# A change to a kernel

A Trainium2 kernel in raw Bass. Each change is traced through the code before it is run; then its result is given, and at the end why.

## The inputs

From the reference program:

~~~python
D_MODEL = 1024
BATCH = 1
SEQ = 256
DEPTH = 2
N_MIXERS = 2
SSM_EXPAND = 2
D_INNER = SSM_EXPAND * D_MODEL
HEAD_DIM = 64
N_SSM_HEADS = D_INNER // HEAD_DIM
N_GROUPS = 4
HEADS_PER_GROUP = N_SSM_HEADS // N_GROUPS
D_STATE = 128
SSM_CONV = 4
CONV_DIM = D_INNER + 2 * N_GROUPS * D_STATE
IN_PROJ_DIM = 2 * D_INNER + 2 * N_GROUPS * D_STATE + N_SSM_HEADS
CHUNK = 128
CF_KERNEL = 31
N_MEM = 256
XA_HEADS = 4
XA_HEAD_DIM = D_MODEL // XA_HEADS
D_FF = 2816
FFN_CONV = 3
EPS = 1e-6
_first_inputs = first_inputs
_narrow_inputs = first_inputs
PLE_DIM = 256
D_FF_2 = 4 * D_MODEL
NORM_EPS = 1e-6
ROPE_THETA = 500000.0
ROPE_FRACTION = 4
Q_BLOCK = 128
SB_HEADS = 8
SB_HEAD_DIM = 64
DIFF_HEADS = 4
DIFF_HEAD_DIM = 64
DIFF_V_DIM = 2 * DIFF_HEAD_DIM
SB_WIDTH = SB_HEADS * SB_HEAD_DIM
DIFF_QK_WIDTH = DIFF_HEADS * 2 * DIFF_HEAD_DIM
DIFF_V_WIDTH = DIFF_HEADS * DIFF_V_DIM
EVEN_IN_WIDTH = 3 * SB_WIDTH + 2 * DIFF_QK_WIDTH + DIFF_V_WIDTH
MOBA_HEADS = 16
MOBA_BLOCK = 256
def setup_inputs(seed=0):
    out = dict(first_inputs(seed))
    for name, value in second_inputs(seed + 1).items():
        if name != "x":
            out[name + "_2"] = value
    for name, value in third_inputs(seed + 2).items():
        if name != "x":
            out[name + "_3"] = value
    return out
def setup_inputs(seed=0):
    import zlib
    import numpy as np
    out = dict(_drawn_inputs(seed))
    spreads = {}
    factors = {'diff_lam_q1_2': 3.185,
     'diff_lam_k1_2': 2.752,
     'diff_lam_q2_2': 4.681,
     'diff_lam_k2_2': 3.238,
     'ple_norm_2': 2.827,
     'attn_norm_w_3': 4.043,
     'hg_lower_bound_3': 3.491,
     'hg_out_norm_w_3': 5.549,
     'mla_q_norm_w_3': 8.0,
     'mla_kv_norm_w_3': 8.0,
     'ffn_norm_w_3': 3.725,
     'router_group_b_3': 31.192,
     'router_expert_b_3': 8.0,
     'final_norm_w_3': 7.839}
    for name, (base, spread) in spreads.items():
        noise = np.random.default_rng([zlib.crc32(name.encode()), seed]).standard_normal(out[name].shape)
        drawn = base * np.exp(spread * noise) if base else spread * noise
        out[name] = __import__('jax').numpy.asarray(drawn.astype(out[name].dtype))
    for name, factor in factors.items():
        out[name] = (out[name] * factor).astype(out[name].dtype)
    return out
~~~

## The kernel

This version passes the check below. Parts that the changes do not touch are left out, as marked.

~~~python
import math
from contextlib import ExitStack
import numpy as np
import concourse.bass as bass
from concourse import mybir
F32 = mybir.dt.float32
I32 = mybir.dt.int32
ACT = mybir.ActivationFunctionType
ALU = mybir.AluOpType
AX = mybir.AxisListType
P = 128
T = 256
D = 1024
DC = D // P
# ... lines 15 to 29 left out
LINEARS = [
# ... lines 31 to 33 left out
    ("pw1", 8, 8, 1), ("pw2", 8, 4, 1),
    ("xa_k1", 8, 4, 1), ("xa_v1", 8, 4, 1), ("xa_q1", 8, 4, 1), ("xa_o1", 8, 4, 1),
# ... lines 36 to 52 left out
ORDER += whole("pw1") + [("xa_k1", 2), ("xa_k1", 3), ("xa_v1", 0), ("proj0", 0), ("proj0", 1), ("xa_v1", 1), ("proj0", 2), ("proj0", 3)]
ORDER += whole("pw2") + [("xa_v1", 2)]
ORDER += [("xa_q1", 0), ("xa_q1", 1), ("xa_q1", 2), ("xa_v1", 3), ("xa_q1", 3)] + whole("xa_o1")
# ... lines 56 to 97 left out
for _name, _n in [
# ... lines 99 to 102 left out
    ("attn3", 8), ("hg_lb", 16), ("hg_on", 1), ("mla_qn", 3), ("mla_kn", 2), ("ffn3", 8), ("final3", 8),
# ... lines 104 to 108 left out
CON = {"ident": 0, "ones": 128, "upto": 256, "from": 384, "cmask": 512, "iota": 896, "eps": 960, "order": 961, "late": 969, "share": 1033}
# ... lines 110 to 125 left out
        self.eng, self.sem, self.n = eng, sem, 0
# ... lines 127 to 129 left out
    def wait(self):
        self.eng.wait_ge(self.sem, self.n)
# ... lines 132 to 145 left out
rank_mm fits_ready moe_out htok_mm htok_ready gsel_ready gwsel_ready gather_mm xc_ready spread_mm spread_ready
# ... lines 147 to 149 left out
sq_pair sq_sum pre_stat pre_std xg_ready h_ready x_final
mem1_ready swept_conv swept_gate conv_mm conv_out
part_done second_in second_std hn_gate block_ready""".split()
def program(nc, io):
    with ExitStack() as ctx:
# ... lines 155 to 158 left out
        H = sb("normed_residual", [P, DC, T])
# ... lines 160 to 162 left out
        CT = sb("constants", [P, NCON])
# ... lines 164 to 169 left out
        PB = [ctx.enter_context(nc.psum_tensor(f"bank{b}", [P, 512], F32)) for b in range(8)]
        sem = {n: ctx.enter_context(nc.semaphore(n)) for n in SEMS}
# ... lines 172 to 175 left out
        ones = CT[:, CON["ones"]:CON["ones"] + P]
# ... lines 177 to 192 left out
        ht = lambda t: H[:, t, :]
# ... lines 194 to 227 left out
        def sweep_step_pe(pe, pairs, src, kc, first=0, last=7, arrival=True):
            for name, p in pairs:
                b, u = bank_of(name, p), unit_of(name, p, 0)
                if kc == first:
# ... lines 232 to 235 left out
                for m in range(2):
                    mm = nc.tensor.matmul(PB[b][:, m * T:m * T + T], W[:, u % SLOTS, kc, m * P:m * P + P], src(kc),
                                          start=(kc == first and m == 0), stop=(kc == last), skip_group_check=True)
                if kc == last:
                    mm.then_inc(sem["unit_used"], 1)
        PRE = {name: n for n, name in enumerate((
            "b1_0_in", "gate", "b1_0_mix", "xa_in0", "xa_out0", "ff_in0", "ff_out0", "b1_1_in", "b1_1_mix", "xa_in1", "xa_out1", "ff_in1",
            "ff_out1", "b2_0_in", "mlp0", "ple0", "b2_1_in", "mlp1", "ple1", "b3_in", "ffn3", "final3"))}
        GAIN = {name: n for n, name in enumerate(("b1_0_in", "xa_in0", "ff_in0", "b1_1_in", "xa_in1", "ff_in1", "b2_0_in", "mlp0", "ple0",
                                                  "b2_1_in", "mlp1", "ple1", "b3_in", "ffn3", "final3"))}
# ... lines 246 to 251 left out
        SUMS = {}
        for name in PRE:
            if name not in DIRECT:
                SUMS[name] = len(SUMS) + (name == "ffn3")
        LAST_DIRECT = tuple(n for n in PRE if "_out" in n or "_mix" in n or n == "ffn3")
        def sums_pool(eng, own, name, base=SQ):
            at = SQ_AT[name]
            for p in range(1, 3 if name in LAST_DIRECT else 4):
# ... lines 260 to 263 left out
                if name != "ffn3" or p < 2:
                    own(ins)
            if name != "ffn3":
                own.wait()
                ins = nc.gpsimd.tensor_tensor(A[:, base, :], A[:, base, :], A[:, base + 1, :], ALU.add)
            ins.then_inc(sem["sq_sum"], 1)
        def pre_stats_pe(pe, norm, second=None):
            pe.wait_ge(sem["sq_sum"], SUMS[norm] + 1)
            mm = nc.tensor.matmul(STAT, ones, A[:, SQ, :], start=True, stop=True)
# ... lines 273 to 275 left out
        def sweep_pe(pe, norm, pairs, stats_after, second=None):
            for kc in range(8):
                pe.wait_ge(sem["xg_ready"], 4 * GAIN[norm] + kc // 2 + 1)
                sweep_step_pe(pe, pairs, xgt, kc)
                if kc == stats_after:
                    pre_stats_pe(pe, norm, second)
# ... lines 282 to 299 left out
        def rstd_dve(dve, own, norm):
# ... lines 301 to 305 left out
            for k in range(2):
                nc.vector.tensor_tensor(H[:, 4 * k:4 * k + 4, :], XG[:, 4 * k:4 * k + 4, :],
# ... lines 308 to 321 left out
        def norm_pe(pe, name):
            i, n, at = NORM[name]
            for t in range(n):
                pe.wait_ge(sem["sq_ready"], at + t + 1)
                mm = nc.tensor.matmul(STAT, ones, squared(n, t), start=(t == 0), stop=(t == n - 1))
# ... lines 327 to 429 left out
        def weights_dve(dve, own, a0, comps, causal, lam=None):
# ... lines 431 to 455 left out
        def attend_dve(dve, own, heads, a0, b0, comps, causal, scale, lam=None):
# ... lines 457 to 628 left out
        def ssm_pe(pe):
# ... lines 630 to 643 left out
            for c in range(2):
                for k in range(DC):
                    mm = nc.tensor.matmul(DTP[:, c, :], H[:, k, c * P:c * P + P], WDT[:, k, :], start=(k == 0),
# ... lines 647 to 654 left out
            nc.tensor.matmul(PB[5][:, 64:96], ones, DTA[:, 0, :], start=True, stop=True)
# ... lines 656 to 849 left out
        def ssm_pool(pool, own):
# ... lines 851 to 887 left out
            ins.then_inc(sem["sq_sum"], 1)
# ... lines 889 to 911 left out
        def post_stats_pe(pe, name, p0, p1):
            if p0 == 0 and name in SUMS:
                pe.wait_ge(sem["sq_sum"], SUMS[name] + 1)
            for p in range(p0, p1):
                if p in (1, 2) and name in SUMS:
                    continue
                pe.wait_ge(sem["sq_pair"], SQ_AT[name] + p + 1)
                for t in ((0,) if p == 0 and name in SUMS else (2 * p, 2 * p + 1)):
                    mm = nc.tensor.matmul(STAT, ones, A[:, SQ + t, :], start=(t == 0), stop=(t == DC - 1))
# ... lines 921 to 938 left out
        def post_act(act, name, lin, bias=None, first=0, stop=4):
            for p in range(first, stop):
# ... lines 941 to 958 left out
        def post_dve(dve, own, name, lin, norm, gain, factor=None):
# ... lines 960 to 977 left out
        def ssm_out_pe(pe):
            for p in range(4):
                for m in range(2):
                    half_pe(pe, "ssm_out", p, m, tiles(Z),
                            ready=(lambda e, kc: e.wait_ge(sem["gate_gain"], kc // 2 + 1)) if p == 0 else None)
                    if p == 0 and m == 1:
                        pe.wait_ge(sem["sq_sum"], SUMS["gate"] + 1)
                        for t in range(2):
                            mm = nc.tensor.matmul(PB[6][:, 0:T], ones, A[:, SQ2 + t, :], start=(t == 0), stop=(t == 1))
# ... lines 987 to 1014 left out
        def xattn_pool(pool, own, l):
            if l:
                sums_pool(pool, own, "xa_in1")
            else:
                sums_pool(pool, own, "xa_out0")
        def conf_pool(pool, own):
            sums_pool(pool, own, "b1_1_in")
# ... lines 1022 to 1026 left out
        XA_PAIRS = {0: (("xa_q0", 0), ("xa_q0", 1), ("xa_v0", 0), ("xa_q0", 2), ("xa_v0", 1), ("xa_q0", 3), ("xa_v0", 2),
                        ("xa_v0", 3)),
                    1: (("xa_q1", 2), ("xa_v1", 3), ("xa_q1", 3))}
# ... lines 1030 to 1049 left out
                if a:
                    pe.wait_ge(sem["pts_ready"], a)
                transpose_pe(flat(SM + 2 * (a % 4), 2), PB[6], False).then_inc(sem["pt_mm"], 1)
            if s in XA_PV[l]:
                h = XA_PV[l].index(s)
                a = a0 + h
                pe.wait_ge(sem["pts_ready"], a + 1)
                wait_evac(pe, f"xa_v{l}", h)
                if a:
                    pe.wait_ge(sem["o_evac"], a)
                v = flat(XV[l], 8).rearrange("p (m n) -> p m n", m=2)
                pt = flat(PTS + 2 * (a % 2), 2)
                for d in range(2):
                    for m in range(2):
                        mm = nc.tensor.matmul(PB[7][:, d * T:d * T + T], v[:, m, (2 * h + d) * P:(2 * h + d) * P + P],
                                              pt[:, m * T:m * T + T], start=(m == 0), stop=(m == 1))
                mm.then_inc(sem["o_mm"], 1)
        def xattn_pe(pe, l):
            if l == 0:
                memory_pe(pe, "xa_k0", 1)
                memory_pe(pe, "xa_k0", 2)
# ... lines 1071 to 1077 stand in the diff
                if name.startswith("xa_v"):
                    memory_half_pe(pe, name, p, s % 2)
                else:
                    half_pe(pe, name, p, s % 2, ht, ready=h_after(f"xa_in{l}"))
                xattn_slot_pe(pe, l, s)
            for kc in range(8):
                pe.wait_ge(sem["o_evac"], XA_A0[l] + kc // 2 + 1)
                sweep_step_pe(pe, whole(f"xa_o{l}"), tiles(XO), kc)
                xattn_slot_pe(pe, l, n + kc)
            post_fill_pe(pe, f"xa_out{l}", 0)
        def memory_copy_act(act, name, p):
            l = int(name[-1])
            dst = token_pair(XV[l], p, D) if name.startswith("xa_v") else A[:, XK[l] + 2 * p:XK[l] + 2 * p + 2, :]
            copy_pair_act(act, name, p, dst)
        def xattn_act(act, own, l):
            if l == 0:
                memory_copy_act(act, "xa_k0", 0)
                squares_act(act, "xa_in0", x_after("b1_0_mix"))
                memory_copy_act(act, "xa_k0", 1)
                std_act(act, "xa_in0")
                memory_copy_act(act, "xa_k0", 2)
                memory_copy_act(act, "xa_k0", 3)
            else:
                squares_act(act, "xa_in1", x_after("b1_1_mix"))
                std_act(act, "xa_in1")
# ... lines 1103 to 1124 left out
        def xattn_dve(dve, own, l):
            rstd_dve(dve, own, f"xa_in{l}")
            if l:
                for p in range(2):
                    scaled_dve(dve, "xa_q1", p, A[:, XQ + 2 * p:XQ + 2 * p + 2, :])
# ... lines 1130 to 1136 left out
            post_dve(dve, own, f"xa_out{l}", f"xa_o{l}", f"ff_in{l}", g1(l, 4))
        FF, UG, UV = 0, 22, 26
# ... lines 1139 to 1196 left out
        def ffn_block_pe(pe, l, n):
# ... lines 1198 to 1200 left out
            if name == "ffn_in":
                first, last, src, at, mix = True, True, H, 0, h_mixed
            else:
                first, last, src, at, mix = g == 0, g == 2, A, FF + 8 * g, lambda k: ffn_mixed(l, g, k)
            pe.wait_ge(arrived[u % SLOTS], 16 * (u // SLOTS + 1))
            if first and q >= 2:
# ... lines 1207 to 1209 left out
            seventh_pe(b0[:, 0:128], w[:, 0:c, lo], src[:, at:at + c, lo], c, first, last)
# ... lines 1211 to 1215 left out
            seventh_pe(b1[:, 0:128], w[:, c:2 * c, hi], mix(3), c, first, last)
# ... lines 1217 to 1259 left out
            own.wait()
            own(nc.vector.tensor_tensor(late, half.unsqueeze(1).broadcast_to([P, 2, P]),
                                        b1[:, 128:384].rearrange("p (n t) -> p n t", n=2), ALU.add))
            own.wait()
            nc.vector.tensor_tensor(out[:, 1, :].rearrange("p (n t) -> p n t", n=2),
                                    late[:, 1].unsqueeze(1).broadcast_to([P, 2, P]),
                                    b1[:, 0:256].rearrange("p (n t) -> p n t", n=2), ALU.add)
            nc.vector.tensor_tensor(out[:, 0, hi], late[:, 0], b0[:, 384:512], ALU.add).then_inc(sem["block_ready"], 1)
        CB0 = {0: 12, 1: 35}
        def branch(base, q):
            return lambda j: A[:, base + 2 * (q % 2) + j, :]
        def swept_tile(p):
            return A[:, SWEPT + 2 * p:SWEPT + 2 * p + 2, :]
        def conv_source(name, p):
            return swept_tile(p) if p < 2 else bank(bank_of(name, p))
        def wait_conv(eng, l, p):
            if p < 2:
                eng.wait_ge(sem["swept_conv"], 3 * l + p + 3)
            else:
                wait_evac(eng, f"ffn_in{l}", p)
# ... lines 1280 to 1286 stand in the diff
            for p in range(2, 22):
                if p in IN_PAIRS:
                    n = IN_PAIRS.index(p)
                    if l and n == 1:
                        pe.wait_ge(sem["exp_out"], 1)
                    ffn_block_pe(pe, l, n)
                else:
                    for m in range(2):
                        half_pe(pe, name, p, m, ht, ready=h_after(f"ff_in{l}") if p == 2 else None)
            for n in range(len(IN_PAIRS), len(FFN_UNITS)):
                ffn_block_pe(pe, l, n)
            for p in range(FFN_OUT_WHOLE, 4):
                for m in range(2):
                    half_pe(pe, out, p, m, tiles(FF))
                    if p == 3 and m == 0:
                        post_stats_pe(pe, f"ff_out{l}", 0, 3)
            post_fill_pe(pe, f"ff_out{l}", 3)
        def ffn_act(act, own, l):
            name = f"ffn_in{l}"
            squares_act(act, f"ff_in{l}", x_after(f"xa_out{l}"))
            std_act(act, f"ff_in{l}")
# ... lines 1308 to 1339 left out
            post_act(act, f"ff_out{l}", f"ffn_out{l}", first=3)
# ... lines 1341 to 1346 left out
        def ffn_taps_dve(dve, own, l, p):
            name, q, first = f"ffn_in{l}", p // 2, branch(UV if p % 2 else UG, p // 2)
# ... lines 1349 to 1352 left out
            for s in range(1, 3):
                for j in range(2):
                    d = first(j)
# ... lines 1356 to 1363 left out
        def ffn_dve(dve, own, l):
# ... lines 1365 to 1371 left out
            rstd_dve(dve, own, f"ff_in{l}")
            for p in range(2):
                scaled_dve(dve, name, p, swept_tile(p))
            dve.wait_ge(sem["h_ready"], 2 * GAIN[f"ff_in{l}"] + 2)
            mix_first_dve(own, H, 0, 4, h_mixed)
            mix_across_dve(H, 0, 4, h_mixed)
            mix_rest_dve(own, H, 0, 4, h_mixed)
# ... lines 1379 to 1419 left out
            if l == 0:
                post_dve(dve, own, "ff_out0", "ffn_out0", "b1_1_in", g1(1, 0))
            else:
                post_dve(dve, own, "ff_out1", "ffn_out1", "b2_0_in", lambda t: vec("attn2", t))
        def ffn_pool(pool, own, l):
            sums_pool(pool, own, f"ff_in{l}")
# ... lines 1426 to 1428 left out
            for q in range(11):
                pool.wait_ge(sem["sg_ready"], 11 * l + q + 1)
                wait_conv(pool, l, 2 * q + 1)
                nc.gpsimd.tensor_tensor(A[:, FF + 2 * q:FF + 2 * q + 2, :], A[:, UG + 2 * (q % 2):UG + 2 * (q % 2) + 2, :],
                                        A[:, UV + 2 * (q % 2):UV + 2 * (q % 2) + 2, :], ALU.mult).then_inc(sem["ff_ready"], 1)
            sums_pool(pool, own, f"ff_out{l}")
        CIN, CV, SIG, SWEPT1 = 0, 8, 16, 84
        cvt = tiles(CV)
        MEAN = A[:, 20, :]
        DVE_TILES = ((2, 3), (6, 7))
        POOL_TILES = ((0, 1), (4,))
        PE_TILE = 5
        TAP_BANK = {2: PB[4][:, 0:T], 3: PB[4][:, T:512], 6: PB[5][:, 0:T], 7: PB[5][:, T:512]}
        TAPS, PRODS, CPROD = CF_K - 1, 4, 22
        def diag(k):
            return A[:, 32 + k // 2, k % 2 * P:k % 2 * P + P]
        def pw1_swept(p):
            return A[:, SWEPT1 + 2 * p:SWEPT1 + 2 * p + 2, :]
        def wait_glu(eng, q):
            if q == 0:
                eng.wait_ge(sem["swept_conv"], 5)
# ... lines 1450 to 1456 stand in the diff
            memory_pe(pe, "xa_k1", 2)
            wait_glu(pe, 2)
            pe.wait_ge(sem["conv_base"], CB0[1])
            for k in range(CF_K):
                mm = nc.tensor.matmul(PB[6][:, k:T], diag(CF_K - 1 - k), A[:, CIN + PE_TILE, 0:T - k], start=(k == 0),
                                      stop=(k == CF_K - 1))
            mm.then_inc(sem["mean_mm"], 1)
            memory_pe(pe, "xa_k1", 3)
            memory_pe(pe, "xa_v1", 0)
            for n, t in enumerate((5, 2, 3, 0, 1, 6, 7, 4)):
                if n in (5, 7):
                    proj_pe(pe, 0, n // 7)
                if t == PE_TILE:
                    pe.wait_ge(sem["cv_base"], 5)
                elif t in TAP_BANK:
                    pe.wait_ge(sem["cv_ready"], 1 if t in DVE_TILES[0] else 2)
                else:
                    pe.wait_ge(sem["conv_out"], TAPS if t in POOL_TILES[0] else 2 * TAPS)
                mm = nc.tensor.matmul(PB[7][:, T:512], ones, cvt(t), start=(n == 0), stop=(n == 7))
            mm.then_inc(sem["mean_mm"], 1)
            memory_pe(pe, "xa_v1", 1)
# ... lines 1478 to 1487 left out
        def conf_act(act, own):
            squares_act(act, "b1_1_in", x_after("ff_out0"))
            std_act(act, "b1_1_in")
            for q in range(4):
                if q == 0:
                    wait_evac(act, "pw1", 0)
                    src = pw1_swept(0)
                else:
                    b = wait_pair(act, "pw1", 2 * q)
# ... lines 1497 to 1530 left out
        def glu_dve(dve, q):
            if q == 0:
                dve.wait_ge(sem["swept_gate"], 1)
                wait_evac(dve, "pw1", 1)
                src = pw1_swept(1)
            else:
                wait_evac(dve, "pw1", 2 * q)
                b = wait_pair(dve, "pw1", 2 * q + 1)
# ... lines 1539 to 1585 left out
        def conf_dve(dve, own):
            rstd_dve(dve, own, "b1_1_in")
            for p in range(2):
                scaled_dve(dve, "pw1", p, pw1_swept(p))
# ... lines 1590 to 1604 left out
            post_dve(dve, own, "b1_1_mix", "pw2", "xa_in1", g1(1, 2))
# ... lines 1606 to 1621 left out
        def rot_dve(dve, own, r, name, p, pair):
            wait_evac(dve, name, p)
            partner_dve(dve, own, r, pair, A[:, RS + 2 * (r % 2):RS + 2 * (r % 2) + 2, :], PARTNER2)
        def rot_pool(pool, own, r, name, p, pair):
            wait_evac(pool, name, p)
            c = A[:, QC + 2 * (r % 2):QC + 2 * (r % 2) + 2, :]
            own(nc.gpsimd.tensor_tensor(c, pair, COS[:, :].unsqueeze(1).broadcast_to([P, 2, T]), ALU.mult))
            own.wait()
            pool.wait_ge(sem["rs_ready"], r + 1)
            nc.gpsimd.tensor_tensor(pair, c, A[:, RS + 2 * (r % 2):RS + 2 * (r % 2) + 2, :],
# ... lines 1632 to 1640 left out
        def stick_tail_pe(pe, j):
# ... lines 1642 to 1644 left out
            nc.tensor.matmul(o[:, P:T], ones, s[:, T:384], start=False, stop=True)
# ... lines 1646 to 1686 left out
        EVEN = [(n, p) for p in range(2) for n in ("ab_bq", "ab_bk", "ab_bv")] + \
# ... lines 1688 to 1700 left out
        def even_pair(i):
            name, p = EVEN[i]
            tokens = name in ("ab_av", "ab_bv")
            return name, p, tokens
        def even_slot_pe(pe, s):
# ... lines 1706 to 1742 left out
            if s in HEADNORM:
                n = HEADNORM.index(s)
                pe.wait_ge(sem["hn_sq"], n + 1)
                nc.tensor.matmul(PB[6][:, :], ones, flat(SQ + 2 * n, 2), start=True, stop=True).then_inc(sem["hn_stat"], 1)
            if s in STICK_RS:
                stick_tail_pe(pe, STICK_RS.index(s))
            seven = s in DIFF_PV or s in STICK_SO[1::2]
            if seven:
                if before(DIFF_PV, s):
                    pe.wait_ge(sem["o_evac"], B0["diff"] + before(DIFF_PV, s))
                if before(STICK_SO, s):
                    pe.wait_ge(sem["so_evac"], before(STICK_SO, s) // 2 * 2)
            if s in DIFF_PV:
                h = DIFF_PV.index(s)
                b = B0["diff"] + h
                pe.wait_ge(sem["pts_ready"], b + 1)
                if h % 2 == 0:
                    wait_evac(pe, "ab_bv", h // 2)
                pt = flat(PTS + 2 * (b % 2), 2)
                nc.tensor.matmul(PB[7][:, 0:T], v[:, 0, h * P:h * P + P], pt[:, 0:T], start=True, stop=False)
                nc.tensor.matmul(PB[7][:, P:T], v[:, 1, h * P:h * P + P], pt[:, T:T + P], start=False,
                                 stop=True).then_inc(sem["o_mm"], 1)
            if s in STICK_SO[1::2]:
                j = STICK_SO.index(s) - 1
                if j % 4 == 0:
# ... lines 1768 to 1774 stand in the diff
            half_pe(pe, "ab_bv", 0, 1, ht, True)
            for s in range(18):
                name, p, tokens = even_pair(3 + s // 2)
                half_pe(pe, name, p, s % 2, ht, tokens)
                even_slot_pe(pe, s)
            for i, kc in enumerate(OUT_ORDER):
                if kc >= 4:
                    pe.wait_ge(sem["hn_out"], (kc - 4) // 2 + 1)
                else:
                    pe.wait_ge(sem["so_evac"], 2 * kc + 2)
                sweep_step_pe(pe, whole("ab_out"), tiles(EO), kc, OUT_ORDER[0], OUT_ORDER[-1])
                even_slot_pe(pe, 18 + i)
        def even_slot_act(act, own, s):
            if s in DIFF_T:
                pts_act(act, B0["diff"] + DIFF_T.index(s), PB[6], True)
            if s in DIFF_PV:
                h = DIFF_PV.index(s)
                o_act(act, B0["diff"] + h, A[:, EO + 4 + h, :], PB[7][:, 0:T])
                if h % 2:
                    q = h // 2
                    act.wait_ge(sem["o_evac"], B0["diff"] + h + 1)
# ... lines 1796 to 1822 left out
        def even_act(act, own):
            squares_act(act, "b2_0_in", x_after("ff_out1"))
            std_act(act, "b2_0_in")
# ... lines 1826 to 1861 left out
        def even_dve(dve, own):
            rstd_dve(dve, own, "b2_0_in")
# ... lines 1864 to 1876 left out
        def even_pool(pool, own):
            pool.wait_ge(sem["sincos"], 2)
            load_pool(pool, flat(48, 3), io["strict"])
            sums_pool(pool, own, "b2_0_in")
            for r, (name, p, pair) in enumerate(even_rot):
                rot_pool(pool, own, r, name, p, pair)
# ... lines 1883 to 1930 left out
        def moba_pe(pe):
            sweep_pe(pe, "b2_1_in", [("mb_q", 0), ("mb_k", 0)], 4)
# ... lines 1933 to 1984 left out
        def moba_pool(pool, own):
            for r, (name, p, pair) in enumerate(moba_rot):
                rot_pool(pool, own, R0 + r, name, p, pair)
# ... lines 1988 to 2053 left out
        def block_pe(pe, l, k):
            u, q, first, last = block_unit(l, k), block_pair(k), opens(k), closes(k)
            w = W[:, u % SLOTS]
            b0, b1 = PB[4 + 2 * (q % 2)], PB[5 + 2 * (q % 2)]
            if k < FF1_BLOCKS:
                src, mix_of, base = H, mixed_h, 0
# ... lines 2060 to 2063 left out
            if first and q >= 2:
# ... lines 2065 to 2067 left out
            product_pe(b0[:, 0:128], w[:, 0:4, lo], src[:, base:base + 4, lo], first, last)
# ... lines 2069 to 2073 left out
            product_pe(b1[:, 0:128], w[:, 4:8, hi], mix_of(3), first, last)
# ... lines 2075 to 2116 left out
        def mlp_pe(pe, l):
            sweep_pe(pe, f"mlp{l}", whole(f"ff1_{l}")[0:MLP_SWEEP], 4)
# ... lines 2119 to 2143 left out
        def mlp_dve(dve, own, l):
# ... lines 2145 to 2152 left out
            mix_early_dve(own, H, 0, mixed_h)
            mix_late_dve(own, H, 0, mixed_h)
# ... lines 2155 to 2183 left out
        def ple_pe(pe, l):
            sweep_pe(pe, f"ple{l}", whole(f"gate{l}")[0:2], 2)
# ... lines 2186 to 2270 left out
        def second_stats_pe(pe):
            pe.wait_ge(sem["sq_sum"], SUMS["b3_in"] + 2)
            for t in range(2):
                mm = nc.tensor.matmul(PB[6][:, 0:T], ones, A[:, SQ3 + t, :], start=(t == 0), stop=(t == 1))
            return mm
        def second_sums_pool(pool, own):
# ... lines 2277 to 2284 left out
            ins.then_inc(sem["sq_sum"], 1)
# ... lines 2286 to 2339 left out
        def slot3_pe(pe, s):
# ... lines 2341 to 2354 left out
            if HN_AT <= s < HN_AT + 4:
# ... lines 2356 to 2359 left out
                nc.tensor.matmul(PB[2 + q % 2][:, :], ones, flat(HB + 2 * q, 2), start=True,
# ... lines 2361 to 2434 left out
        def block3_pe(pe):
            sweep_pe(pe, "b3_in", whole("hf"), 2, second_stats_pe)
# ... lines 2437 to 2629 left out
        def block3_dve(dve, own):
# ... lines 2631 to 2641 left out
            for k in range(2):
                nc.vector.tensor_tensor(H[:, 4 * k:4 * k + 4, :], XG[:, 4 * k:4 * k + 4, :],
# ... lines 2644 to 2697 left out
            for p in range(4):
                add_pair_dve(dve, "wout", p)
                gain_dve(dve, "ffn3", p, lambda t: vec("ffn3", t))
# ... lines 2701 to 2713 left out
        def block3_pool(pool, own):
# ... lines 2715 to 2730 left out
            sums_pool(pool, own, "ffn3", SQF)
# ... lines 2732 to 2770 left out
        def route_pair_pe(pe, p):
            pe.wait_ge(sem["xg_ready"], 4 * GAIN["ffn3"] + p + 1)
# ... lines 2773 to 2790 left out
        def token_stats_pe(pe, first, last):
            for t in range(first, last):
                for c in range(2):
                    mm = nc.tensor.matmul(PB[6][:, c:c + 1], A[:, SQF + t, c * P:c * P + P], ones[:, 0:1],
# ... lines 2795 to 2811 left out
        def router_dve(dve, own):
            dve.wait_ge(sem["pre_std"], PRE["ffn3"] + 1)
# ... lines 2814 to 2887 left out
        FREED = [XG[:, :, :].rearrange("p c t -> p (c t)"), H[:, :, :].rearrange("p c t -> p (c t)")]
# ... lines 2889 to 2913 left out
            return MOE_DOUBLES * i + d
        def moe_pe(pe):
            pe.wait_ge(sem["sq_sum"], SUMS["ffn3"] + 1)
            token_stats_pe(pe, 0, 2)
            pe.wait_ge(sem["sq_pair"], SQ_AT["ffn3"] + 4)
            pe.wait_ge(sem["xg_ready"], 4 * GAIN["ffn3"] + 4)
            token_stats_pe(pe, 6, 8).then_inc(sem["pre_stat"], 1)
            route_pair_pe(pe, 3)
            pe.wait_ge(sem["pre_std"], PRE["ffn3"] + 1)
            seed_pe(pe, 2)
            pe.wait_ge(sem["htok_ready"], 4)
            for b in range(2):
                seed_pe(pe, b)
            pe.wait_ge(sem["wt_ready"], 1)
            n = NEXP + BLOCKS_MOE
            nc.tensor.matmul(PB[1][:, 0:n], upto, RANKED[:, 0, :], start=True, stop=True)
            nc.tensor.matmul(PB[1][:, n:2 * n], ones, RANKED[:, 0, :], start=True, stop=False)
            nc.tensor.matmul(PB[1][:, n:2 * n], upto, RANKED[:, 1, :], start=False, stop=True)
            for cols, weight in ((slice(0, NEXP), ones), (slice(NEXP, n), share)):
                for c in range(2):
                    mm = nc.tensor.matmul(PB[1][:, 2 * n + cols.start:2 * n + cols.stop], weight, SEL[:, c, cols], start=(c == 0),
# ... lines 2935 to 2940 stand in the diff
                compact_pe(pe)
            with pe.Else():
# ... lines 2943 to 2952 stand in the diff
                act.wait_ge(sem["moe_out"], b + 1)
                nc.scalar.activation(H[:, 2 * b:2 * b + 2, :], bank(4 + b), ACT.Square).then_inc(sem["sq_pair"], 1)
        def moe_act(act, own):
            act.wait_ge(sem["pre_stat"], PRE["ffn3"] + 1)
            nc.scalar.activation(TSTD, PB[6][:, 0:2], ACT.Sqrt, scale=1.0 / D, bias=eps).then_inc(sem["pre_std"], 1)
            htok_act(act, 3)
            act.wait_ge(sem["rt_log"], 1)
            own(nc.scalar.activation(GE_, GD, ACT.Exp))
            nc.scalar.activation(RAT, RAT, ACT.Exp).then_inc(sem["rt_exp"], 1)
            act.wait_ge(sem["fits_ready"], 1)
            most = act.value_load(FITS[0:1, :], min_val=0, max_val=T)
            with act.If(most < SLOTN + 1):
                compact_act(act)
            with act.Else():
                dense_act(act)
            nc.scalar.activation(WARM, eps, ACT.Sqrt)
            final_squares_act(act, 2)
            act.wait_ge(sem["pre_stat"], PRE["final3"] + 1)
            nc.scalar.activation(STD[:, :], PB[0][:, 0:T], ACT.Sqrt, scale=1.0 / D, bias=eps).then_inc(sem["pre_std"], 1)
        def moe_dve(dve, own):
            router_dve(dve, own)
            select_first_dve()
            weights_of_dve(dve, own)
            most = dve.value_load(FITS[0:1, :], min_val=0, max_val=T)
            with dve.If(most < SLOTN + 1):
                compact_dve(dve)
            with dve.Else():
# ... lines 2980 to 2985 stand in the diff
            dve.wait_ge(sem["pre_std"], PRE["final3"] + 1)
            own(nc.vector.reciprocal(R[:, :], STD[:, :]))
            own.wait()
            for b in range(4):
                x = XG[:, 2 * b:2 * b + 2, :]
                nc.vector.tensor_tensor(x, x, R[:, :].unsqueeze(1).broadcast_to([P, 2, T]), ALU.mult).then_inc(sem["out_ready"], 1)
        hd = tiles(HD)
        def dense_pair_pe(pe, i, q, rest=False):
            last = rest and q == PAIRS % PERIOD - 1
            def double(d):
                whole = PAIRS - PAIRS % PERIOD
                return double_of(whole + q, d) - MOE_DOUBLES * whole if rest else MOE_DOUBLES * q + d
            for e in range(2):
                pe.wait_ge(sem["up_taken"], 4 * PERIOD * i + (4 * q + 2 * e + 1))
                for w in range(2):
                    for half in range(2):
                        wait_double(pe, double(up_double(w, half)), i)
                    for m in range(4):
                        o = PB[2 * w + m // 2][:, m % 2 * T:m % 2 * T + T]
                        for k in range(8):
                            tile = expert_unit(double(up_double(w, k // 4)), e)
# ... lines 3007 to 3025 left out
        def dense_pe(pe):
            pe.wait_ge(sem["gsel_ready"], 2)
            for k in range(8):
                for c in range(2):
                    mm = nc.tensor.transpose(PB[k // 2][:, (k % 2) * T + c * P:(k % 2) * T + c * P + P],
                                             HTOK[:, c, k * P:k * P + P], ident)
                if k % 2:
                    mm.then_inc(sem["gather_mm"], 1)
            pe.wait_ge(sem["xc_ready"], 4)
            with pe.Fori(0, PAIRS // PERIOD) as i:
                for q in range(PERIOD):
                    dense_pair_pe(pe, i, q)
            for q in range(PAIRS % PERIOD):
                dense_pair_pe(pe, PAIRS // PERIOD, q, True)
            pe.wait_ge(sem["dn_taken"], 4 * NEXP + 1)
            for k in range(8):
                for c in range(2):
                    mm = nc.tensor.transpose(PB[k // 2][:, (k % 2) * T + c * P:(k % 2) * T + c * P + P],
                                             acc[:, c, k * P:k * P + P], ident)
                if k % 2:
                    mm.then_inc(sem["tr_mm"], 1)
            for b in range(4):
                pe.wait_ge(sem["x_done"], b + 1)
                nc.tensor.matmul(PB[4 + b][:, :], ident, X[:, 2 * b:2 * b + 2, :], start=True, stop=True).then_inc(sem["moe_out"], 1)
# ... lines 3050 to 3056 stand in the diff
                    act.wait_ge(sem["up_taken"], 4 * i + 2 * e + 1)
                    act.wait_ge(sem["ua_mm"], 2 * i + e + 1)
                    for j in range(2):
                        nc.scalar.activation(flat(SILU + 2 * j, 2), PB[j][:, :], ACT.Silu).then_inc(sem["up_act"], 1)
# ... lines 3061 to 3066 stand in the diff
            dve.wait_ge(sem["xc_ready"], 4)
            nc.vector.memset(flat(HID, 4), 0.0).then_inc(sem["up_taken"], 1)
            nc.vector.memset(flat(ACC, 8), 0.0).then_inc(sem["dn_taken"], 1)
            with dve.Fori(0, NEXP // 2) as i:
                for e in range(2):
                    dve.wait_ge(sem["ug_mm"], 2 * i + e + 1)
                    for j in range(2):
                        dve.wait_ge(sem["up_act"], 4 * i + 2 * e + j + 1)
                        nc.vector.tensor_tensor(flat(HID + 2 * j, 2), PB[2 + j][:, :], flat(SILU + 2 * j, 2),
                                                ALU.mult).then_inc(sem["up_taken"], 1)
                    dve.wait_ge(sem["dn_taken"], 8 * i + 4 * e + 1)
                    for j in range(2):
                        dve.wait_ge(sem["dn_mm"], 4 * i + 2 * e + j + 1)
                        for c in range(2):
                            a = acc[:, c, 512 * j:512 * j + 512]
                            nc.vector.scalar_tensor_tensor(out=a, in0=PB[4 + 2 * j + c][:, :],
                                                           scalar=WTE[:, c, bass.ds(2 * i + e, 1)], in1=a,
                                                           op0=ALU.mult, op1=ALU.add).then_inc(sem["dn_taken"], 1)
            for p in range(4):
                dve.wait_ge(sem["tr_mm"], p + 1)
# ... lines 3087 to 3103 left out
        GSEL_STEP, GATHER_STEP, XC_STEP = {("pair", 0): 1}, {("pair", 0): 2}, {("pair", 0): 2}
        for i in range(1, PAIRS):
            if block_before(i) is not None:
                GSEL_STEP["block", block_before(i)] = len(GSEL_STEP) + 1
                at, xc = max(GATHER_STEP.values()), max(XC_STEP.values())
                GATHER_STEP["block", block_before(i)] = at + 2
                XC_STEP["ranks", block_before(i)] = xc + 2
                XC_STEP["block", block_before(i)] = xc + 4
            GSEL_STEP["pair", i] = len(GSEL_STEP) + 1
            GATHER_STEP["pair", i] = max(GATHER_STEP.values()) + 2
            XC_STEP["pair", i] = max(XC_STEP.values()) + 2
        def sorted_rows(k):
            return A[:, SORTED[k // 2], k % 2 * P:k % 2 * P + P]
        def gather_first_pe(pe):
            pe.wait_ge(sem["gsel_ready"], GSEL_STEP["pair", 0])
            for k in range(8):
                for c in range(2):
                    mm = nc.tensor.matmul(PB[k // 4][:, k % 4 * PAIR:(k % 4 + 1) * PAIR], HTOK[:, c, k * P:k * P + P],
                                          GSEL[:, c, :], start=(c == 0), stop=(c == 1))
                if k % 4 == 3:
                    mm.then_inc(sem["gather_mm"], 1)
        def sort_block_pe(pe, b):
# ... lines 3126 to 3129 left out
            for h in range(2):
                if h:
                    pe.wait_ge(sem["xc_ready"], XC_STEP["ranks", b])
# ... lines 3133 to 3135 left out
                mm.then_inc(sem["gather_mm"], 1)
        def gather_pe(pe, i):
            if block_before(i) is not None:
                pe.wait_ge(sem["xc_ready"], XC_STEP["block", block_before(i)])
            pe.wait_ge(sem["gsel_ready"], GSEL_STEP["pair", i])
            for k in range(8):
                mm = nc.tensor.matmul(PB[k // 4][:, k % 4 * PAIR:(k % 4 + 1) * PAIR], sorted_rows(k), GSEL[:, 0, :],
                                      start=True, stop=True)
                if k % 4 == 3:
                    mm.then_inc(sem["gather_mm"], 1)
        LAST_SPREAD = A[:, 12, :]
        def scatter_pe(pe, first=0, stop=8, last=False):
            for d in range(first, stop):
                mm = nc.tensor.matmul(PB[4 + d // 2][:, d % 2 * T:d % 2 * T + T], YEX[:, d * P:d * P + P],
                                      LAST_SPREAD if last else SPREAD, start=False, stop=True, skip_group_check=True)
                if last and d % 2:
                    mm.then_inc(sem["moe_out"], 1)
        def down_pe(pe, i, j, rows_of=range(4)):
            n = double_of(i, down_double(j))
            if rows_of[0] == 0:
                wait_double(pe, n, 0)
            else:
                signal, base = free_slot(5)
                pe.wait_ge(signal, base + 16)
            for k in rows_of:
                for e in range(2):
                    rows = slice(e * SLOTN, e * SLOTN + SLOTN)
                    mm = nc.tensor.matmul(PB[3 - j][rows, :], HIDT[:, k, rows], expert_unit(n, e)[:, k, :], start=(k == 0),
                                          stop=(k == 3))
# ... lines 3165 to 3172 stand in the diff
                    for k in range(4):
                        for e in range(2):
                            rows = slice(e * SLOTN, e * SLOTN + SLOTN)
                            mm = nc.tensor.matmul(PB[w][rows, :], GATHERED[:, 4 * half + k, rows], expert_unit(n, e)[:, k, :],
                                                  start=(half == 0 and k == 0), stop=(half == 1 and k == 3))
                            if k == 3:
                                mm.then_inc(sem["unit_used"], 1)
        def turn_pe(pe, i, hidden, spread):
            pe.wait_ge(sem["hid_ready"], i + 1)
            for k in range(4):
                mm = nc.tensor.transpose(hidden[:, k * P:k * P + P], CHID[:, k * P:k * P + P], ident)
            mm.then_inc(sem["hidt_mm"], 1)
            pe.wait_ge(sem["gwsel_ready"], i + 1)
            for c in range(2):
                mm = nc.tensor.transpose(spread[:, c * P:c * P + P], GWSEL[:, c, :], ident)
            mm.then_inc(sem["spread_mm"], 1)
        def compact_pair_pe(pe, i):
            up_pe(pe, i)
            pe.wait_ge(sem["y_out"], 2 * i + 2)
            pe.wait_ge(sem["spread_ready"], i + 1)
            scatter_pe(pe)
            turn_pe(pe, i, PB[2], PB[3])
# ... lines 3195 to 3198 left out
                gather_pe(pe, i + 1)
            pe.wait_ge(sem["hidt_ready"], i + 1)
            pe.wait_ge(sem["spread_ready"], i + 2)
            down_pe(pe, i, 0)
            if i < PAIRS - 2:
                down_pe(pe, i, 1)
            if sorts:
                gather_pe(pe, i + 1)
        def last_pair_pe(pe):
            i = PAIRS - 1
            up_pe(pe, i)
            pe.wait_ge(sem["y_out"], NEXP - 1)
            scatter_pe(pe, 0, 4)
            down_pe(pe, i - 1, 1)
            turn_pe(pe, i, PB[0], PB[1])
            pe.wait_ge(sem["y_out"], NEXP)
            scatter_pe(pe, 4, 8)
            pe.wait_ge(sem["hidt_ready"], i + 1)
            pe.wait_ge(sem["spread_ready"], i + 2)
            down_pe(pe, i, 0)
            down_pe(pe, i, 1, range(0, 2))
# ... lines 3220 to 3230 stand in the diff
        def pair_silu_act(act, used):
            act.wait_ge(sem["unit_used"], used)
            nc.scalar.activation(CSILU, PB[0][:, :], ACT.Silu).then_inc(sem["silu_ready"], 1)
        def turned_act(act, i, hidden, spread, dst):
            act.wait_ge(sem["hidt_mm"], i + 1)
            nc.scalar.activation(HIDT.rearrange("p k s -> p (k s)"), hidden[:, :],
                                 ACT.Identity).then_inc(sem["hidt_ready"], 1)
            act.wait_ge(sem["spread_mm"], i + 1)
            nc.scalar.activation(dst, spread[:, 0:T], ACT.Identity).then_inc(sem["spread_ready"], 1)
        def y_act(act, j, used):
            act.wait_ge(sem["unit_used"], used)
            nc.scalar.activation(YEX[:, 512 * j:512 * j + 512], PB[3 - j][:, :], ACT.Identity).then_inc(sem["y_out"], 1)
        def compact_pair_act(act, i):
            used = PAIR_UNITS * i + DENSE_UNITS
            pair_silu_act(act, used + 6)
            turned_act(act, i, PB[2], PB[3], SPREAD)
            y_act(act, 0, used + 10)
            if i < PAIRS - 2:
                y_act(act, 1, used + 12)
        def last_pair_act(act):
            used = PAIR_UNITS * (PAIRS - 1) + DENSE_UNITS - 2
# ... lines 3252 to 3279 left out
        def block_ranks_dve(dve, b):
            n = NEXP // BLOCKS_MOE
            dve.wait_ge(sem["rank_mm"], 2 + b)
            nc.vector.tensor_scalar(RANK2[:, n * b:n * b + n], PB[1][:, n * b:n * b + n], -1.0, None,
                                    ALU.add).then_inc(sem["xc_ready"], 1)
            nc.vector.tensor_copy(TR2[:, b:b + 1], PB[1][:, WIDE_SEL - 1:WIDE_SEL]).then_inc(sem["xc_ready"], 1)
            dve.wait_ge(sem["xc_ready"], XC_STEP["ranks", b])
        def sorted_dve(dve, b):
            for h in range(2):
                dve.wait_ge(sem["gather_mm"], GATHER_STEP["block", b] - 1 + h)
                for t in (2 * h, 2 * h + 1):
                    ins = nc.vector.tensor_copy(A[:, SORTED[t], :], PB[h][:, t % 2 * T:t % 2 * T + T])
                ins.then_inc(sem["xc_ready"], 1)
# ... lines 3293 to 3299 left out
        def gathered_dve(dve, i):
            for half in range(2):
                dve.wait_ge(sem["gather_mm"], GATHER_STEP["pair", i] - 1 + half)
                nc.vector.tensor_copy(flat(12 + 2 * half, 2), PB[half][:, :]).then_inc(sem["xc_ready"], 1)
# ... lines 3304 to 3483 left out
def stream(inp):
# ... lines 3485 to 3490 left out
    pw1 = inp["cf_pw1_w"][0]
    def woven(first, second):
        n = first.shape[1] // T
        return np.concatenate([m[:, T * k:T * k + T] for k in range(n) for m in (first, second)], 1)
    mats = {
        "ssm_x": inp["ssm_in_w"][0][:, 2048:5120], "ssm_z": inp["ssm_in_w"][0][:, 0:2048], "ssm_out": inp["ssm_out_w"][0],
        "pw1": woven(pw1[:, D:], pw1[:, :D]), "pw2": inp["cf_pw2_w"][0],
# ... lines 3498 to 3582 left out
~~~

## The check

Each version is built for the chip and then run in the instruction-level simulator with its race detector on. The run must end, and the outputs must be finite and agree with the reference within bounds. A version can fail by a data race, a semaphore race, a deadlock, NaN or inf, wrong values, a read of memory that it has not written, or a refusal by the build. The simulator fills memory that was never written with NaN and refuses most reads of bytes that still belong to an earlier tile.

## Change 1, to the kernel above

~~~diff
--- before.py
+++ after.py
@@ -1071,7 +1071,7 @@
                 pre_stats_pe(pe, "xa_in0")
                 memory_pe(pe, "xa_k0", 3)
             else:
-                sweep_pe(pe, "xa_in1", [("xa_q1", 0), ("xa_q1", 1)], 4)
+                sweep_pe(pe, "xa_in1", [("xa_q1", 0), ("xa_q1", 1)], 5)
             n = 2 * len(XA_PAIRS[l])
             for s in range(n):
                 name, p = XA_PAIRS[l][s // 2]
@@ -1280,7 +1280,7 @@
         def ffn_pe(pe, l):
             name = f"ffn_in{l}"
             out = f"ffn_out{l}"
-            sweep_pe(pe, f"ff_in{l}", [(name, 0), (name, 1)], 4)
+            sweep_pe(pe, f"ff_in{l}", [(name, 0), (name, 1)], 5)
             if l:
                 pe.wait_ge(sem["exp_in"], 1)
                 nc.tensor.matmul(PB[6][:, 0:8], ones, LAMP, start=True, stop=True).then_inc(sem["cols_mm"], 1)
@@ -1450,7 +1450,7 @@
             else:
                 wait_evac(eng, "pw1", 2 * q + 1)
         def conf_pe(pe):
-            sweep_pe(pe, "b1_1_in", [("pw1", 0), ("pw1", 1)], 4)
+            sweep_pe(pe, "b1_1_in", [("pw1", 0), ("pw1", 1)], 5)
             for p in range(2, 8):
                 for m in range(2):
                     half_pe(pe, "pw1", p, m, ht, ready=h_after("b1_1_in") if p == 2 else None)
@@ -1768,7 +1768,7 @@
                     wait_evac(pe, "ab_av", j // 4)
                 stick_out_pe(pe, j)
         def even_pe(pe):
-            sweep_pe(pe, "b2_0_in", EVEN[0:2], 4)
+            sweep_pe(pe, "b2_0_in", EVEN[0:2], 5)
             half_pe(pe, "ab_bv", 0, 0, ht, True, h_after("b2_0_in"))
             pe.wait_ge(sem["exp_out"], 1)
             pe.wait_ge(sem["pre_std"], PRE["b2_0_in"] + 1)
@@ -2935,6 +2935,7 @@
                                           stop=(c == 1))
             mm.then_inc(sem["rank_mm"], 1)
             seed_pe(pe, 3)
+            gather_first_pe(pe)
             pe.wait_ge(sem["fits_ready"], 1)
             most = pe.value_load(FITS[0:1, :], min_val=0, max_val=T)
             with pe.If(most < SLOTN + 1):
@@ -2943,10 +2944,13 @@
                 dense_pe(pe)
             final_stats_pe(pe, 4).then_inc(sem["pre_stat"], 1)
         def final_stats_pe(pe, first):
+            if first == 0:
+                pe.wait_ge(sem["sq_sum"], SUMS["ffn3"] + 2)
+                return nc.tensor.matmul(PB[0][:, 0:T], ones, H[:, 0, :], start=True, stop=False)
             for t in range(first, first + 4):
                 if t % 2 == 0:
                     pe.wait_ge(sem["sq_pair"], SQ_AT["final3"] + t // 2 + 1)
-                mm = nc.tensor.matmul(PB[0][:, 0:T], ones, H[:, t, :], start=(t == 0), stop=(t == 7))
+                mm = nc.tensor.matmul(PB[0][:, 0:T], ones, H[:, t, :], start=False, stop=(t == 7))
             return mm
         def final_squares_act(act, first):
             for b in range(first, first + 2):
@@ -2980,6 +2984,10 @@
                 dense_dve(dve)
             for b in range(4):
                 dve.wait_ge(sem["sq_pair"], SQ_AT["final3"] + b + 1)
+                if b == 1:
+                    own(nc.vector.tensor_tensor(H[:, 0:2, :], H[:, 0:2, :], H[:, 2:4, :], ALU.add))
+                    own.wait()
+                    nc.vector.tensor_tensor(H[:, 0, :], H[:, 0, :], H[:, 1, :], ALU.add).then_inc(sem["sq_sum"], 1)
                 for t in (2 * b, 2 * b + 1):
                     own(nc.vector.tensor_scalar(XG[:, t, :], PB[4 + b][:, t % 2 * T:t % 2 * T + T], vec("final3", t), None,
                                                 ALU.mult))
@@ -3050,7 +3058,7 @@
             final_stats_pe(pe, 0)
         def dense_act(act):
             for p in range(4):
-                act.wait_ge(sem["gather_mm"], p + 1)
+                act.wait_ge(sem["gather_mm"], GATHER_STEP["pair", 0] + p + 1)
                 nc.scalar.activation(A[:, HD + 2 * p:HD + 2 * p + 2, :], bank(p), ACT.Identity).then_inc(sem["xc_ready"], 1)
             with act.Fori(0, NEXP // 2) as i:
                 for e in range(2):
@@ -3061,6 +3069,7 @@
             final_squares_act(act, 0)
         def dense_dve(dve):
             dve.wait_ge(sem["htok_ready"], 4)
+            dve.wait_ge(sem["gather_mm"], GATHER_STEP["pair", 0])
             for c in range(2):
                 ins = nc.vector.tensor_scalar(HTOK[:, c, :], HTOK[:, c, :], TR[:, c:c + 1], None, ALU.mult)
             ins.then_inc(sem["gsel_ready"], 1)
@@ -3165,8 +3174,8 @@
                     if k == 3:
                         mm.then_inc(sem["unit_used"], 1)
         def up_pe(pe, i):
-            pe.wait_ge(sem["xc_ready"], XC_STEP["pair", i])
             for half in range(2):
+                pe.wait_ge(sem["xc_ready"], XC_STEP["pair", i] - 1 + half)
                 for w in range(2):
                     n = double_of(i, up_double(w, half))
                     wait_double(pe, n, 0)
@@ -3220,11 +3229,10 @@
             pe.wait_ge(sem["y_out"], NEXP + 1)
             scatter_pe(pe, 0, 4, True)
             down_pe(pe, i, 1, range(2, 4))
-            final_stats_pe(pe, 0)
             pe.wait_ge(sem["y_out"], NEXP + 2)
             scatter_pe(pe, 4, 8, True)
+            final_stats_pe(pe, 0)
         def compact_pe(pe):
-            gather_first_pe(pe)
             for i in range(PAIRS - 1):
                 compact_pair_pe(pe, i)
             last_pair_pe(pe)
~~~

### Trace

1. The hunks in order.
 - `xattn_pe`, `ffn_pe`, `conf_pe`, `even_pe`: `stats_after` goes from 4 to 5. This moves the STAT matmul and its `sq_sum` wait.
 - `moe_pe`: `gather_first_pe` runs before the `fits_ready` wait and the branch. It touches PB[0], PB[1], `gsel_ready`, `gather_mm`, HTOK and GSEL.
 - `final_stats_pe`: the first half becomes one matmul on H tile 0 after `sq_sum >= SUMS["ffn3"] + 2`; PB[0] is the target.
 - `moe_dve`: at b == 1 two adds over H tiles 0 to 3 raise `sq_sum`.
 - `dense_act`: the `gather_mm` thresholds are raised by GATHER_STEP.
 - `dense_dve`: a `gather_mm` wait before HTOK is scaled.
 - `up_pe`: the `xc_ready` wait is split by half; GATHERED, PB[0] and PB[1].
 - `last_pair_pe` and `compact_pe`: `final_stats_pe(pe, 0)` moves after the last scatter, and the old gather call goes.

2. Stats at 5. Can the sweep now wait on something that needs the statistics? The wait is `4 * GAIN[norm] + kc // 2 + 1`. For kc = 4 and kc = 5, kc // 2 is 2, so both wait for the same value, 4*GAIN+3. The extra step before the STAT matmul adds no new gain dependency. The accumulating sweep banks are the same either way. This closes on the arithmetic.

3. The early gather. It waits for `GSEL_STEP["pair", 0]` = 1. `dense_pe` waits for `gsel_ready >= 2`, while `dense_dve` shows one increment, so in the dense path the first increment precedes the branch. No cycle through the branch appears. The gather overwrites PB[0] and PB[1], and PB[1] earlier held the rank sums. The DVE lines that read those sums and raise `gsel_ready` and `fits_ready` are left out, so whether a rank read may still be pending is not settled here.

4. Dense counts. The first gather raises `gather_mm` at k = 3 and k = 7, to 2. The four transposes then raise it to 3, 4, 5, 6. `dense_act` waits for 2 + p + 1, that is 3 to 6, matching. HTOK is read by the gather and scaled in place by `dense_dve`; the new wait for 2 orders the read before the write. `dense_pe` waits for `gsel_ready` 2, raised after that scaling, so no circle arises. GATHER_STEP is bound later in the same enclosing function, yet before these bodies can be called with the role code that follows.

5. `up_pe`, operand side. `gathered_dve` does `nc.vector.tensor_copy(flat(12 + 2 * half, 2), PB[half][:, :]).then_inc(sem["xc_ready"], 1)`. For pair 0, XC_STEP is 2: the copy of PB[0] gives 1 and the copy of PB[1] gives 2. Half 0 reads `GATHERED[:, 4 * half + k, rows]` for indices 0 to 3; if GATHERED is the view of A tiles 12 to 15, those are the first copy's 512 columns. For a later pair the last two `xc_ready` increments are again the two copies, since `XC_STEP["pair", i] = max(...) + 2`. The read of SBUF is covered by the split wait.

6. `up_pe`, output side. Did the old wait protect anything besides GATHERED? The loop is half, then w in 0, 1, and the matmul writes `PB[w][rows, :]` with `start=(half == 0 and k == 0)`. Run it for half = 0:
 - wait `xc_ready >= XC_STEP["pair", i] - 1`: only PB[0] has been copied out;
 - w = 0 writes PB[0], which is free;
 - w = 1 writes PB[1], still within half 0, with `xc_ready` possibly one short.
 The copy of PB[1] is exactly the one whose increment is first awaited at half = 1, after both w have already written. So TensorE overwrites PB[1] while VectorE may be reading the gathered columns 4 to 7 out of it.

7. Does anything else order that write after the copy? Between the wait and the w = 1 matmuls stands `wait_double(pe, n, 0)`, a wait for expert weights by its use, whose body is left out; `down_pe` shows the form of such waits, a slot signal raised by 16, so a DMA. Weight arrival does not follow from the DVE copy. `n` names only the weight double.

8. Does an earlier PE wait imply it? For a middle pair, `gather_pe(pe, i + 1)` comes either before `down_pe(pe, i, 0)` or, where `sorts` holds, at the very end of `compact_pair_pe`. In the second case nothing lies between the gather and `up_pe(pe, i + 1)`. In the first, the waits are `hidt_ready >= i + 1`, `spread_ready >= i + 2` and those of `down_pe` for its weights; the first of these is raised by ACT in `turned_act` after transposes issued before the gather. Neither printed ACT wait depends on the DVE copy of pair i+1. The final trip, `last_pair_pe`, begins with `up_pe(pe, i)` too. For pair 0 the wait on `fits_ready` lies between, but its place against the first copy is not printed; the later pairs suffice.

9. Could timing alone save it? The w = 0 trip issues eight matmuls before w = 1, giving the copy time, but no semaphore records that. The Trainium skill's PSUM page states that TensorE writing and VectorE reading one bank and quadrant raise a collision with no arbitration, and asks for a semaphore guard by bank. The rows of two experts together cover the partitions the full-width copy reads, so quadrants coincide. The detector needs only the missing order.

10. Final statistics. `sq_sum`: `SUMS["ffn3"]` was shifted by one for the second b3_in sum; PE already met +1 at the start of `moe_pe`. The new DVE increment gives +2. The DVE adds follow `sq_pair` waits for b = 0 and b = 1, so ACT's squares in H tiles 0 to 3 are complete. `own.wait()` orders the second add after the first. The total of four tiles lands in H tile 0, and the PE wait covers the read. Tiles 4 to 7 accumulate with `start=False` after the `start=True` matmul, in PE order.

11. Does the new wait close a circle? DVE needs `moe_out` 1 and 2 through ACT's squares. In the compact path all last scatters now precede `final_stats_pe(pe, 0)`; in `dense_pe` the four `moe_out` matmuls precede it too. ACT's squares of banks 6 and 7 do not need the statistics. No deadlock.

12. Ranking. The certain fault is the unordered PB[1] access between `up_pe` at half 0, w = 1 and the second copy in `gathered_dve`, repeated in each later compact pair. The PB[1] rank question of step 3 would, if real, be the same kind. The dense bookkeeping and the final sum appear sound. The simulator is expected to report a data race on PB[1], provided the inputs take the compact branch.

Verdict before the run: it fails with a data race (chance of passing: 5 in 100).

### Result

The version failed with a data race.

~~~text
PsumBankConflict: PSUM bank conflict (core 0): PE WRITE(bank1) and the earlier DVE READ(bank1) both use PSUM bank 1, partitions 0-31, and nothing orders them: the earlier instruction is DVE instruction #2464 and engine PE is only synchronized with DVE instructions through #2463.
Prior Instruction I-19354 : DVE TensorCopy wait:S[gather_mm]>=2 out=[dt.float32@arena_set+3584:[[29696, 128], [1, 512]]] in=[dt.float32@bank1_set:[[512, 128], [1, 512]]]  update:S[xc_ready]++1
Current Instruction I-8650 :  PE Matmult wait:S[piece_in1]>=32 out=[dt.float32@bank1_set:[[512, 64], [1, 512]]] in=[dt.float32@arena_set+13312:[[29696, 128], [1, 512]], dt.float32@arena_set+3072:[[29696, 128], [1, 64]]] start_tensor_calc=True stop_tensor_calc=False tile_size=(128, 64) tile_position=(0, 0) 
  F
~~~

## Trying a fix

Step 6 found this. PE I-8650 is the w = 1, half 0 start into bank1; DVE I-19354 is the second pair-0 copy (gather_mm>=2), #2464, one past #2463. PB[1] needs the full XC_STEP before its first write; waiting there keeps the early w = 0 start.

~~~diff
--- before.py
+++ after.py
@@ -3176,6 +3176,7 @@
         def up_pe(pe, i):
             for half in range(2):
-                pe.wait_ge(sem["xc_ready"], XC_STEP["pair", i] - 1 + half)
                 for w in range(2):
+                    if half == 0:
+                        pe.wait_ge(sem["xc_ready"], XC_STEP["pair", i] - 1 + w)
                     n = double_of(i, up_double(w, half))
                     wait_double(pe, n, 0)
~~~

At half 0 the w = 0 matmuls wait for the copy of PB[0], which supplies tiles 12 and 13, and the w = 1 matmuls wait for the copy of PB[1]. Half 1 is covered by that second wait in PE order. The waited counts are unchanged and both copies precede anything that needs these matmuls, so no circle arises. The remaining risk is a hidden fault in the moved final statistics or the left-out rank reads; their printed orders look sound. Chance of passing: 86 in 100.

The patched version passed the check.

The pass confirms the split of the wait by bank. It cures the fault: the PB[1] write now follows the second copy, while w = 0 of half 0 can still go ahead of it. It gives up only the overlap of half 0, w = 1 with that copy. The patched version was not run on a chip, and no run tested the change's other hunks one by one.

## Why change 1 failed

Before the change the full wait for `XC_STEP["pair", i]` stood ahead of both loops and protected both banks, as outputs as well as the gathered columns. The deciding rule is the Trainium skill's PSUM page: TensorE and VectorE on one bank and quadrant must be ordered by a semaphore. A chip that overlaps them raises the collision error and mostly returns wrong reads, so the harm is real; not run.

The trace in hindsight. The verdict before the run was right, by the right cause. Step 6 decided it. Step 4 is false in "The four transposes then raise it": 8 × 2 = 16 transposes are issued, and four of them carry increments, giving 3 to 6. Step 8 left pair 0 open because lines are left out; the message shows pair 0 itself racing, and the same fault in later pairs is likely but was not reported. Step 3's doubt over rank reads in PB[1] rested on left-out lines; the patched version keeps the early gather, so the simulator raised no objection there. Step 5 hedged on the GATHERED view; the message's offset 3072, tile 12, agrees with it.

To carry over. When a wait for several copies is split by operand half, check what else the full wait guarded: here the later copy's source bank was also an output bank, written in the first half.
